# A change to a kernel

A Trainium2 kernel in Tile. Each change is traced through the code before it is run; then its result is given, and at the end why.

## The inputs

From the reference program:

~~~python
D_MODEL = 1024
BATCH = 1
SEQ = 1024
DEPTH = 2
DEC_BATCH = 8
DEC_SEQ = 16
PAST_LEN = 2048
CHUNK = 64
Q_BLOCK = 128
N_MIX_LAYERS = (DEPTH + 1) // 2
N_POOL_LAYERS = DEPTH // 2
A_DK = 128
A_DV = 128
A_HEADS = (D_MODEL // 2) // A_DV
A_W = A_HEADS * A_DK
B_DQK = 64
B_DV = 2 * B_DQK
B_HEADS = (D_MODEL // 2) // B_DV
B_W = B_HEADS * B_DV
IN_COLS = 4 * A_W + 3 * B_W
MIX_W = A_HEADS * A_DV + B_W
POOL_WINDOWS = (2, 4, 8, 16)
POOL_GROUP = D_MODEL // len(POOL_WINDOWS)
POOL_HIST = max(POOL_WINDOWS) - 1
D_FF = 256 * math.ceil(8 * D_MODEL / 3 / 256)
CONV_W = 3
NUM_BUCKETS = 32
MAX_DISTANCE = 128
DN_ALPHA = (2 * DEPTH) ** 0.25
DN_BETA = (8 * DEPTH) ** -0.25
LN_EPS = 1e-5
RMS_EPS = 1e-6
kernel_name = "hgrn2_diffattn_pool_convffn_stream"
_drawn_inputs = setup_inputs
def setup_inputs(seed: int = 0) -> dict:
    key = jax.random.key(seed)
    ks = jax.random.split(key, 24)
    nrm = lambda k, shape, s: jax.random.normal(k, shape, jnp.float32) * s
    return {
        "x_prompt": nrm(ks[0], (BATCH, SEQ, D_MODEL), 1.0),
        "x_sample": nrm(ks[1], (DEC_BATCH, DEC_SEQ, D_MODEL), 1.0),
        "cache_k": nrm(ks[2], (N_MIX_LAYERS, DEC_BATCH, PAST_LEN, B_HEADS, 2 * B_DQK), 1.0),
        "cache_v": nrm(ks[3], (N_MIX_LAYERS, DEC_BATCH, PAST_LEN, B_HEADS, B_DV), 1.0),
        "state_hgrn": nrm(ks[4], (N_MIX_LAYERS, DEC_BATCH, A_HEADS, A_DK, A_DV), 0.5),
        "state_pool": nrm(ks[5], (N_POOL_LAYERS, DEC_BATCH, POOL_HIST, D_MODEL), 1.0),
        "state_ffn_conv": nrm(ks[6], (DEPTH, DEC_BATCH, CONV_W - 1, D_FF), 1.0),
        "w_in_ab": nrm(ks[7], (N_MIX_LAYERS, D_MODEL, IN_COLS), D_MODEL ** -0.5),
        "w_out_ab": nrm(ks[8], (N_MIX_LAYERS, MIX_W, D_MODEL), DN_BETA * MIX_W ** -0.5),
        "lb_logits": nrm(ks[9], (N_MIX_LAYERS, A_W), 0.5),
        "hgrn_norm_g": 1.0 + nrm(ks[10], (N_MIX_LAYERS, A_W), 0.02),
        "diff_lambda": nrm(ks[11], (N_MIX_LAYERS, 4, B_DQK), 0.1),
        "diff_norm_g": 1.0 + nrm(ks[12], (N_MIX_LAYERS, B_DV), 0.02),
        "rel_bias": nrm(ks[13], (NUM_BUCKETS, B_HEADS), 0.2),
        "pool_w": nrm(ks[14], (N_POOL_LAYERS, len(POOL_WINDOWS), POOL_GROUP, POOL_GROUP), DN_BETA * POOL_GROUP ** -0.5),
        "pool_scale": 1.0 + nrm(ks[15], (N_POOL_LAYERS, D_MODEL), 0.02),
        "ffn_w_up": nrm(ks[16], (DEPTH, D_MODEL, 2 * D_FF), D_MODEL ** -0.5),
        "ffn_conv_w": nrm(ks[17], (DEPTH, CONV_W, D_FF), CONV_W ** -0.5),
        "ffn_conv_b": nrm(ks[18], (DEPTH, D_FF), 0.01),
        "ffn_w_down": nrm(ks[19], (DEPTH, D_FF, D_MODEL), DN_BETA * D_FF ** -0.5),
        "ln1_g": 1.0 + nrm(ks[20], (DEPTH, D_MODEL), 0.02),
        "ln1_b": nrm(ks[21], (DEPTH, D_MODEL), 0.01),
        "ln2_g": 1.0 + nrm(ks[22], (DEPTH, D_MODEL), 0.02),
        "ln2_b": nrm(ks[23], (DEPTH, D_MODEL), 0.01),
    }
def setup_inputs(seed=0):
    import zlib
    import numpy as np
    out = dict(_drawn_inputs(seed))
    spreads = {}
    factors = {'hgrn_norm_g': 8.0,
     'diff_norm_g': 8.0,
     'pool_scale': 8.0,
     'ffn_conv_b': 8.0,
     'ln1_b': 3.829,
     'ln2_b': 4.102}
    for name, (base, spread) in spreads.items():
        noise = np.random.default_rng([zlib.crc32(name.encode()), seed]).standard_normal(out[name].shape)
        drawn = base * np.exp(spread * noise) if base else spread * noise
        out[name] = __import__('jax').numpy.asarray(drawn.astype(out[name].dtype))
    for name, factor in factors.items():
        out[name] = (out[name] * factor).astype(out[name].dtype)
    return out
~~~

## The kernel

This version passes the check below. Parts that the changes do not touch are left out, as marked.

~~~python
import math
from contextlib import ExitStack
import numpy as np
import concourse.bass as bass
import concourse.tile as tile
from concourse import mybir
# ... lines 7 to 12 stand in the diff
AX = mybir.AxisListType
PSUM = bass.MemoryType.PSUM
DRAM = bass.MemoryType.DRAM
D = 1024
SEQ = 1024
NS = 8
TS = 16
NTOK = SEQ + NS * TS
NT = NTOK // 128
NPT = SEQ // 128
KD = D // 128
FF = 2816
NF = FF // 128
PAST = 2048
H = 4
DQ = 64
ALPHA = 4.0 ** 0.25
LAM_INIT = 0.8 - 0.6 * math.exp(0.0)
LN_EPS = 1e-5
RMS_EPS = 1e-6
WINDOWS = (2, 4, 8, 16)
HIST = 15
NEG = -1e30
# ... lines 36 to 41 stand in the diff
    nf = np.maximum(n, 1).astype(np.float32)
    large = 8 + (np.log(nf / np.float32(8)) / np.float32(math.log(16.0)) * np.float32(8)).astype(np.int32)
# ... lines 44 to 59 left out
    flips = np.zeros((128, 2, 128), np.float32)
# ... lines 61 to 74 left out
    band = np.zeros((128, 5, 4, 128), np.float32)
# ... lines 76 to 85 left out
        hs, hj = s // 15, s % 15
# ... lines 87 to 92 left out
def hybrid_stream_kernel(ctx: ExitStack, tc: tile.TileContext, i, o, k):
    nc = tc.nc
    ident_d = k["ident"]
    def pool_of(stack, name, bufs, **kw):
        return stack.enter_context(tc.tile_pool(name=name, bufs=bufs, reuse_waits="tile", **kw))
    per = pool_of(ctx, "per", 1)
    ps = pool_of(ctx, "ps", 8, space=PSUM)
    dr = ctx.enter_context(tc.tile_pool(name="dr", bufs=1, space=DRAM))
    wp = pool_of(ctx, "w", 4)
    ident = per.tile([128, 128], F32, name="ident")
    nc.scalar.dma_start(ident, ident_d)
# ... lines 104 to 111 stand in the diff
        nc.tensor.matmul(out, a, b, start=start, stop=stop, skip_group_check=True)
    def mm3(out, ah, al, bh, bl, first, last):
        mm(out, ah, bh, first, False)
        mm(out, ah, bl, False, False)
        mm(out, al, bh, False, last)
    def tr(out, in_, n=128):
        nc.tensor.matmul(out, in_, ident[:n, :n], is_transpose=True)
    def split(hi, lo, src, sub=None):
        nc.scalar.copy(hi, src)
        (sub or nc.vector).tensor_tensor(lo, src, hi, ALU.subtract)
    def raw_tile(name="raw"):
        return wp.tile([128, 1024], F32, tag="raw", name=name, bufs=3)
    def load_piece(src, shape):
        raw = raw_tile()
        pat = "p (a b) -> p a b"
        nc.sync.dma_start(raw.rearrange(pat, b=shape[1]), src)
        return split_piece(raw, shape)
    def split_piece(raw, shape):
        hi = wp.tile([128, 1024], F32R, tag="wh", name="hi")
        lo = wp.tile([128, 1024], F32R, tag="wl", name="lo")
        split(hi, lo, raw, nc.gpsimd)
        pat = "p (a b) -> p a b"
        return hi.rearrange(pat, b=shape[1]), lo.rearrange(pat, b=shape[1])
    def load_cols(w, c0):
        hs, ls = [], []
        for q in range(2):
            hi, lo = load_piece(w[:, 4 * q:4 * q + 4, c0:c0 + 256], (4, 256))
# ... lines 139 to 144 stand in the diff
            for q in range(4):
                tr(p[:, q, :], src[:, (j + q) * 128:(j + q + 1) * 128])
            split(xh[:, j:j + 4, t0:t0 + 128], xl[:, j:j + 4, t0:t0 + 128], p)
    def x_rows(t):
        if t < NPT:
            return i["x_prompt"][0, t * 128:(t + 1) * 128, :]
        return i["x_sample"].rearrange("b q d -> (b q) d")
# ... lines 152 to 161 stand in the diff
        nc.scalar.activation(acc_t, acc_t, AF.Identity, scale=st[:, 2:3], bias=st[:, 3:4])
        (g_eng or nc.vector).tensor_tensor(acc_t, acc_t, g_bc, ALU.mult)
        nc.gpsimd.tensor_tensor(acc_t, acc_t, b_bc, ALU.add)
    def add_res(acc_t, cs, p, sum_col, alpha=ALPHA):
        nc.vector.scalar_tensor_tensor(acc_t[:, cs], acc_t[:, cs], alpha, p, ALU.mult, ALU.add, accum_out=sum_col)
    def bcast(pool, src, tag, name, bufs=1):
        t = pool.tile([128, D], F32, tag=tag, name=name, bufs=bufs)
        nc.scalar.dma_start(t, src.partition_broadcast(128))
        return t
    def drain(g):
        for _ in g:
            pass
    def chain(*gens):
        for g in gens:
            yield from g
    def weave(main, side, per_step):
        due = 0.0
        for _ in main:
            due += per_step
            while due >= 1.0:
                due -= 1.0
                next(side, None)
# ... lines 184 to 186 left out
    t_scr = dr.tile([H, 384], F32, name="t_scr")
# ... lines 188 to 191 left out
    def tm_unit(w, t, out):
        a = t * 128
        for kk in range(KD):
            mm3(out, xh[:, kk, a:a + 128], xl[:, kk, a:a + 128], w[0][kk], w[1][kk], kk == 0, kk == KD - 1)
            if kk == 3:
                yield
    def tm_group(st, name, c0, j, before=None):
        w = load_cols(w_in, c0 + 256 * j)
        cs = slice(256 * j, 256 * j + 256)
        for t0 in range(0, NT, 3):
            sg = st.tile([128, 3, 256], F32, tag="sg", name="sg")
            for tt in range(3):
                if before:
# ... lines 205 to 217 stand in the diff
                op, os_ = (o["k_p"], o["k_s"]) if name == "bk" else (o["v_p"], o["v_s"])
                m = min(3, NPT - t0)
                nc.sync.dma_start(
                    op[0, 0].rearrange("(t p) h c -> p t (h c)", p=128)[:, t0:t0 + m, cs], sg[:, 0:m, :])
# ... lines 222 to 224 left out
    def fm_group(st, c0, which):
        wh, wl = load_cols(w_in, c0)
        for j in range(2):
            h = (c0 % 512) // 128 + j
            c = slice(j * 128, j * 128 + 128)
            z = st.tile([128, NTOK], F32, tag="fs", name="z", bufs=1)
            for (a, n) in CHUNKS:
# ... lines 232 to 238 left out
                yield
            def out_fm(tl, w):
                nc.sync.dma_start(fm_scr[:, :, w, h, :].rearrange("b p t -> p b t"),
                                  tl.rearrange("p (b t) -> p b t", t=128))
# ... lines 243 to 258 stand in the diff
        nc.scalar.dma_start(oneh, k["onehot"])
        pt = bank([H, 384], "pt")
# ... lines 261 to 289 stand in the diff
        lpp = ac.tile([1, 2, DQ], F32, name="lpp")
        nc.vector.tensor_tensor(lpp, lp[:, 0:4:2, :], lp[:, 1:4:2, :], ALU.mult)
        ls = ac.tile([1, 4], F32, name="ls")
# ... lines 293 to 300 left out
        nlam = ac.tile([128, 1], F32, name="nlam")
        nc.vector.tensor_copy(nlam, pl)
        comp = ac.tile([128, 2], F32, name="comp")
        nc.scalar.dma_start(comp, k["comp"])
# ... lines 305 to 310 stand in the diff
        def dup(n, h, g):
            assert (n, h // 2) in done
            dst = pa.tile([128, 4, 2, 2, DQ], F32, tag="dup", name="dup", bufs=2)
            hcs = slice((h % 2) * 128, (h % 2) * 128 + 128)
            src = tm_scr[n][h // 2][g * 512:(g + 1) * 512, hcs].rearrange("(t p) (c d) -> p t c d", p=128, c=2)
# ... lines 316 to 371 left out
                P = sa.tile([128, SEQ], F32, tag=f"P{c}", name="P", bufs=2 - c)
# ... lines 373 to 395 left out
                at = sa.tile([128, 4, 128], F32, tag="at", name="at", bufs=4)
# ... lines 397 to 406 left out
            junk = sa.tile([128, 128], F32, tag="junk", name="junk")
# ... lines 408 to 462 left out
            kt = sa.tile([128, H, 256], F32, tag="kt", name="kt", bufs=2)
# ... lines 464 to 577 left out
    def hgrn(hg, hc):
# ... lines 579 to 584 left out
        S = hc.tile([128, H, 128], F32, name="S")
# ... lines 586 to 598 left out
        def level_prep(bi, mi):
            B = blk[bi]
            q, P, kf, sf = B["q"], B["P"], B["k"], B["sf"]
            m = LEVELS[mi]
# ... lines 603 to 609 stand in the diff
            if m == 1:
# ... lines 611 to 621 left out
        def put(bi, mi):
            B = blk[bi]
            a, b = (B["k"], B["q"]) if mi == 7 else (B["qk", mi],) * 2
            p = bank([128, H, 128], "psc")
            for h in range(H):
                mm(p[:, h, :], a[:, h, :], b[:, h, :], True, True)
            nc.vector.copy_predicated(B["sc"], masks[:, mi:mi + 1, :].to_broadcast([128, H, 128]), p)
# ... lines 629 to 635 stand in the diff
            if bi == NPT:
# ... lines 637 to 640 left out
            nc.gpsimd.tensor_tensor(qb, qb, B["q"], ALU.mult)
            B.update(qb=qb, kb=kb, fl=fl)
        def edge_tr(bi):
            B = blk[bi]
# ... lines 645 to 655 stand in the diff
            B = blk.pop(bi)
            po = bank([128, H, 128], "po")
# ... lines 658 to 669 left out
        def outputs_streams(bi):
            B = blk.pop(bi)
# ... lines 672 to 685 stand in the diff
                            nc.tensor.matmul(po[32 * j:32 * j + 32, h, :],
# ... lines 687 to 693 stand in the diff
                    mm(pS, B["kt"][:, h, :], vb, True, True)
                    for b in range(4):
                        nc.vector.scalar_tensor_tensor(s0[:, b, :], s0[:, b, :], B["fl"][:, h, b0 + b:b0 + b + 1],
# ... lines 697 to 699 left out
            out_rows(bi, po)
        order = [NPT] + list(range(NPT))
        work = []
# ... lines 703 to 709 stand in the diff
                if w == 0:
# ... lines 711 to 722 left out
            if 0 <= n - LAG - 1 < len(work):
                bi, w = work[n - LAG - 1]
                if w == "e":
                    if bi == NPT:
                        yield from outputs_streams(bi)
# ... lines 728 to 860 stand in the diff
                for kk in range(KD):
                    mm3(p, w[0][:, kk, :], w[1][:, kk, :], xh[:, kk, a:a + n], xl[:, kk, a:a + n],
# ... lines 863 to 875 stand in the diff
                    p = up_mm(wa, c)
                    m = min(n, SEQ - a)
                    nc.scalar.copy(ext[:, 2 + a:2 + a + m], p[:, 0:m])
# ... lines 879 to 904 left out
                    order = [(part_a, c) for c in range(3)] + [(part_b, c) for c in range(3)]
# ... lines 906 to 913 stand in the diff
                        cs = slice(512 * j, 512 * j + 512)
                        p = bank([128, 512], "pd")
                        for n, (_, wd, gs) in enumerate(fs):
                            gh, gl = gs[t // 3]
                            mm3(p, gh[:, ts], gl[:, ts], wd[0][:, cs], wd[1][:, cs], n == 0, n == len(fs) - 1)
                        if fs[0][0] == 0:
                            nc.vector.scalar_tensor_tensor(acc[t][:, cs], acc[t][:, cs], ALPHA, p, ALU.mult, ALU.add)
                        elif finish is None:
                            nc.vector.tensor_tensor(acc[t][:, cs], acc[t][:, cs], p, ALU.add)
                        else:
                            add_res(acc[t], cs, p, sums[:, j:j + 1], 1.0)
                    if finish:
                        finish(t, sums)
                    yield
            pend = iter(())
            tail = []
            for f in range(NF):
                gs = {}
# ... lines 932 to 938 stand in the diff
                        next(pend, None)
# ... lines 940 to 953 stand in the diff
                for j in range(n // 128):
                    tr(p[:, j * 128:(j + 1) * 128], cst[:, c0 // 128 + j, :])
                r = cp.tile([18, 512], F32, tag="cst", name="r", bufs=1)
                nc.vector.tensor_copy(r[:, 0:n], p[:, 0:n])
# ... lines 958 to 1013 stand in the diff
                for j in range(2):
                    p = bank([n, 2, 256], "pu")
                    for gg in range(2):
# ... lines 1017 to 1023 left out
            def windows(t, terms):
                sums = sp.tile([128, 4], F32, tag="sums", name="sums")
                if t == 0:
                    nc.scalar.mul(acc[t], acc[t], ALPHA)
                for j in range(2):
                    p = bank([128, 2, 256], "py")
                    for gg in range(2):
# ... lines 1031 to 1037 left out
                        if t == 0:
                            nc.vector.scalar_tensor_tensor(acc[t][:, cs], p[:, gg, :], rc[:, g:g + 1], acc[t][:, cs],
                                                           ALU.mult, ALU.add, accum_out=sums[:, g:g + 1])
                    if t:
                        add_res(acc[t], slice(512 * j, 512 * j + 512), p.rearrange("p g c -> p (g c)"),
# ... lines 1043 to 1054 stand in the diff
                    a = min(n, NPT) * 128
                    us[n] = project(xh[:, :, a:a + 128], xl[:, :, a:a + 128], 128)
                if n == 1:
# ... lines 1058 to 1070 stand in the diff
        "ln1_g", "ln1_b", "ln2_g", "ln2_b"]
# ... lines 1072 to 1097 left out
~~~

## The check

Each version is built for the chip and then run in the instruction-level simulator with its race detector on. The run must end, and the outputs must be finite and agree with the reference within bounds. A version can fail by a data race, a semaphore race, a deadlock, NaN or inf, wrong values, a read of memory that it has not written, or a refusal by the build. The simulator fills memory that was never written with NaN and refuses most reads of bytes that still belong to an earlier tile. Tile gives a tile its slot at its first write; tiles of one tag take their slots in the order in which the code first writes them, while other ready work may be reordered; a deadlock over slots is found when the kernel is built.

## Change 1, to the kernel above

~~~diff
--- before.py
+++ after.py
@@ -7,6 +7,7 @@
 from concourse._compat import with_exitstack
 F32 = mybir.dt.float32
 F32R = mybir.dt.float32r
+BF16 = mybir.dt.bfloat16
 U8 = mybir.dt.uint8
 AF = mybir.ActivationFunctionType
 ALU = mybir.AluOpType
@@ -36,6 +37,8 @@
 CHUNKS = ((0, 384), (384, 384), (768, 384))
 LEVELS = (1, 2, 4, 8, 16, 32, 64)
 LAST = 3
+LATE = 3
+R1, R2, R3, R4, R5 = 84 / 54, 92 / 54, 1.8, 0.52, 1.5
 def rel_bucket(rel):
     base = np.where(rel > 0, 16, 0)
     n = np.abs(rel)
@@ -104,8 +107,13 @@
     eps = per.tile([128, 2], F32, name="eps")
     nc.vector.memset(eps[:, 0:1], LN_EPS)
     nc.vector.memset(eps[:, 1:2], RMS_EPS)
-    xh = per.tile([128, KD, NTOK], F32R, name="xh")
-    xl = per.tile([128, KD, NTOK], F32R, name="xl")
+    prm = [per.tile([128, NF, 20], F32, name=f"prm{l}") for l in range(2)]
+    junk_ln = per.tile([128, D], BF16, name="junk_ln")
+    def x_parts(stack):
+        xp = pool_of(stack, "xp", 1, side="right")
+        return [xp.tile([128, KD, NTOK], F32R, name=n) for n in ("xh", "xl")]
+    x1_s = ctx.enter_context(ExitStack())
+    xh, xl = x_parts(x1_s)
     def bank(shape, name):
         return ps.tile(shape, F32, tag="b", name=name)
     def mm(out, a, b, start, stop):
@@ -139,6 +147,13 @@
             hs += [hi[:, j] for j in range(4)]
             ls += [lo[:, j] for j in range(4)]
         return hs, ls
+    def load_up(l, c0):
+        return load_piece(i["ffn_w_up"][l].rearrange("(k p) c -> p k c", p=128)[:, :, c0:c0 + 128], (8, 128))
+    def load_dn(l, f):
+        raw = raw_tile()
+        nc.sync.dma_start(raw, i["ffn_w_down"][l, f * 128:(f + 1) * 128, :])
+        hi, lo = split_piece(raw, (1, 1024))
+        return hi[:, 0], lo[:, 0]
     def to_xt(src, t0):
         for j in range(0, KD, 4):
             p = bank([128, 4, 128], "pxt")
@@ -152,10 +167,10 @@
     def rms_scale(ss, n):
         nc.scalar.activation(ss, ss, AF.Sqrt, scale=1.0 / n, bias=eps[:ss.shape[0], 1:2])
         nc.vector.reciprocal(ss, ss)
-    def layer_norm(lnp, acc_t, sums, g_bc, b_bc, junk, g_eng=None):
+    def layer_norm(lnp, acc_t, sums, g_bc, b_bc, g_eng=None):
         st = lnp.tile([128, 4], F32, tag="lnst", name="st", bufs=2)
         nc.vector.tensor_scalar(st[:, 0:1], sums[:, 0:1], sums[:, 1:2], -1.0 / D, ALU.add, ALU.mult)
-        nc.scalar.activation(junk, acc_t, AF.Square, bias=st[:, 0:1], accum_out=st[:, 1:2])
+        nc.scalar.activation(junk_ln, acc_t, AF.Square, bias=st[:, 0:1], accum_out=st[:, 1:2])
         nc.scalar.activation(st[:, 2:3], st[:, 1:2], AF.Sqrt, scale=1.0 / D, bias=eps[:, 0:1])
         nc.vector.reciprocal(st[:, 2:3], st[:, 2:3])
         nc.vector.tensor_tensor(st[:, 3:4], st[:, 0:1], st[:, 2:3], ALU.mult)
@@ -205,13 +220,13 @@
                     before(t0 + tt)
                 p = bank([128, 256], "ptm")
                 yield from tm_unit(w, t0 + tt, p)
-                if name == "ag":
-                    nc.scalar.activation(sg[:, tt, :], p, AF.Silu)
-                elif tt % 2:
+                if tt % 2:
                     nc.scalar.copy(sg[:, tt, :], p)
                 else:
                     nc.vector.tensor_copy(sg[:, tt, :], p)
                 yield
+            if name == "ag":
+                nc.scalar.activation(sg, sg, AF.Silu)
             nc.sync.dma_start(
                 tm_scr[name][j][t0 * 128:(t0 + 3) * 128, :].rearrange("(t p) c -> p t c", p=128), sg)
             if name in ("bk", "bv"):
@@ -243,16 +258,16 @@
             if which == "q":
                 out_fm(z, 0)
                 continue
-            ks = st.tile([128, NTOK], F32, tag="ks", name="ks", bufs=1)
-            lf = st.tile([128, NTOK], F32, tag="lf", name="lf", bufs=1)
+            ks = st.tile([128, NTOK], F32, tag="lf", name="ks", bufs=1)
             nc.scalar.activation(ks, z, AF.Sigmoid, scale=-1.0)
             out_fm(ks, 2)
+            lf = st.tile([128, NTOK], F32, tag="lf", name="lf", bufs=1)
             nc.scalar.activation(lf, z, AF.Abs)
             nc.scalar.activation(lf, lf, AF.Exp, scale=-1.0)
             nc.scalar.activation(lf, lf, AF.Ln, bias=1.0)
             nc.vector.scalar_tensor_tensor(lf, z, 0.0, lf, ALU.min, ALU.subtract)
             out_fm(lf, 1)
-    def setup_bias(sa, ac):
+    def setup_table(sa):
         rb = sa.tile([32, H], F32, name="rb", tag="mx", bufs=4)
         nc.scalar.dma_start(rb, i["rel_bias"])
         oneh = sa.tile([32, 384], F32, name="oneh", tag="at", bufs=4)
@@ -261,29 +276,29 @@
         mm(pt, rb, oneh, True, True)
         tsb = sa.tile([H, 384], F32, name="tsb", tag="at", bufs=4)
         nc.vector.tensor_copy(tsb, pt)
-        nc.sync.dma_start(t_scr, tsb)
+        nc.scalar.dma_start(t_scr, tsb)
+    def setup_bias_loads(sa, pa):
         flips = sa.tile([128, 2, 128], F32, name="flips", tag="at", bufs=4)
         nc.scalar.dma_start(flips, k["flips"])
-        hk = sa.tile([128, H, 256], F32, name="hk", tag="P0")
+        hk = pa.tile([128, H, 256], F32, name="hk", tag="dup", bufs=2)
+        hs = sa.tile([128, 144], F32, name="hs", tag="at", bufs=4)
         for h in range(H):
             src = t_scr[h:h + 1, 0:256]
             nc.scalar.dma_start(hk[:, h, :], bass.AP(src.tensor, src.offset, [[1, 128], [1, 256]]))
-        bias = ac.tile([128, H, 256], F32, name="bias")
+            src = t_scr[h:h + 1, 112:272]
+            for c in range(2):
+                r0 = 32 * h + 16 * c
+                nc.scalar.dma_start(hs[r0:r0 + 16, :], bass.AP(src.tensor, src.offset, [[1, 16], [1, 144]]))
+        return flips, hk, hs
+    def setup_bias(bias, flips, hk, hs):
         for h in range(H):
             pb = bank([128, 256], "pb")
             mm(pb, flips[:, 0, :], hk[:, h, :], True, True)
             nc.vector.tensor_copy(bias[:, h, :], pb)
         nc.vector.memset(bias[0:64, :, 192:256], NEG)
-        hs = sa.tile([128, 144], F32, name="hs", tag="P0")
-        for h in range(H):
-            src = t_scr[h:h + 1, 112:272]
-            for c in range(2):
-                r0 = 32 * h + 16 * c
-                nc.scalar.dma_start(hs[r0:r0 + 16, :], bass.AP(src.tensor, src.offset, [[1, 16], [1, 144]]))
         pb = bank([128, 144], "pb")
         mm(pb, flips[:, 1, :], hs, True, True)
         nc.vector.tensor_copy(sbias, pb)
-        return bias
     def setup_lambda(ac):
         lp = ac.tile([1, 4, DQ], F32, name="lp")
         nc.scalar.dma_start(lp, i["diff_lambda"])
@@ -305,6 +320,23 @@
         coef = ac.tile([128, 1], F32, name="coef")
         nc.vector.scalar_tensor_tensor(coef, comp[:, 1:2], nlam, comp[:, 0:1], ALU.mult, ALU.add)
         return nlam, coef
+    def setup_conv(l):
+        r = raw_tile("r")
+        for q, c0 in enumerate(range(0, FF, 1024)):
+            n = min(1024, FF - c0)
+            a, cs = 32 * q, slice(c0, c0 + n)
+            nc.scalar.dma_start(r[a:a + 16, 0:n], i["state_ffn_conv"][l].rearrange("b j f -> (b j) f")[:, cs])
+            nc.scalar.dma_start(r[a + 16:a + 19, 0:n], i["ffn_conv_w"][l][:, cs])
+            nc.scalar.dma_start(r[a + 19:a + 20, 0:n], i["ffn_conv_b"][l:l + 1, cs])
+        yield
+        for q, c0 in enumerate(range(0, FF, 1024)):
+            a, m = 32 * q, min(8, (FF - c0) // 128)
+            pp = bank([128, m, 20], "pp")
+            for j in range(m):
+                nc.tensor.matmul(pp[:, j, :], r[a:a + 20, j * 128:(j + 1) * 128],
+                                 ident[a:a + 20, a:a + 20], is_transpose=True)
+            nc.vector.tensor_copy(prm[l][:, 8 * q:8 * q + m], pp)
+        yield
     def heads_prompt(sa, pa, bias, nlam, gb):
         head = {}
         live = {}
@@ -603,7 +635,7 @@
             g = 512 // (2 * m)
             def v2(x):
                 return x.rearrange("p h (b two j) -> p (h b) two j", two=2, j=m)
-            qk = hg.tile([128, H, 128], F32, tag="qk", name="qk", bufs=4)
+            qk = hg.tile([128, H, 128], F32, tag="qk", name="qk", bufs=6)
             vq, vP, vs = v2(qk), v2(P), v2(sf)
             nc.scalar.activation(vq[:, :, 1, :], vP[:, :, 1, :], AF.Exp)
             nc.gpsimd.tensor_tensor(vq[:, :, 1, :], vq[:, :, 1, :], v2(q)[:, :, 1, :], ALU.mult)
@@ -629,7 +661,7 @@
         def edge_prep(bi):
             B = blk[bi]
             qb = hg.tile([128, H, 128], F32, tag="qb", name="qb")
-            kb = hg.tile([128, H, 128], F32, tag="kb", name="kb", bufs=1)
+            kb = hg.tile([128, H, 128], F32, tag="kb", name="kb")
             nc.scalar.activation(qb, B["P"], AF.Exp)
             nc.scalar.activation(kb, B["sf"], AF.Exp)
             fl = hg.tile([128, H, 8], F32, tag="fl", name="fl")
@@ -645,11 +677,11 @@
             pk = bank([128, H, 128], "pk")
             for h in range(H):
                 tr(pk[:, h, :], B["kb"][:, h, :])
-            kt = hg.tile([128, H, 128], F32, tag="kt", name="kt", bufs=1)
+            kt = hg.tile([128, H, 128], F32, tag="kt", name="kt")
             nc.scalar.copy(kt, pk)
             B["kt"] = kt
         def out_rows(bi, po):
-            os_ = hg.tile([128, H, 128], F32, tag="os", name="os", bufs=1)
+            os_ = hg.tile([128, H, 128], F32, tag="os", name="os")
             nc.scalar.copy(os_, po)
             nc.sync.dma_start(oa_scr[bi * 128:(bi + 1) * 128, :], os_.rearrange("t h c -> t (h c)"))
         def outputs(bi):
@@ -672,14 +704,14 @@
             po = bank([128, H, 128], "po")
             for h in range(H):
                 mm(po[:, h, :], B["sc"][:, h, :], B["v"][:, h, :], True, False)
-                qe = hg.tile([128, 2, 4, 2, 16], F32, tag="qe", name="qe", bufs=1)
+                qe = hg.tile([128, 2, 4, 2, 16], F32, tag="qe", name="qe")
                 nc.gpsimd.memset(qe, 0.0)
                 qv = B["qb"][:, h, :].rearrange("p (j two q) -> p j two q", two=2, q=16)
                 nc.vector.tensor_copy(qe[:, 0, :, 0, :], qv[:, :, 0, :])
                 nc.vector.tensor_copy(qe[:, 1, :, 1, :], qv[:, :, 1, :])
                 for half in range(2):
                     b0 = 4 * half
-                    s0 = hg.tile([128, 4, 128], F32, tag="s0", name="s0")
+                    s0 = hg.tile([128, 4, 128], F32, tag="s0", name="s0", bufs=4)
                     nc.sync.dma_start(s0, i["state_hgrn"][0, b0:b0 + 4, h].rearrange("b k v -> k b v"))
                     for par in range(2):
                         for j in (2 * half, 2 * half + 1):
@@ -687,7 +719,7 @@
                                              qe[:, par, j].rearrange("p a q -> p (a q)"),
                                              s0[:, 2 * j + par - b0, :], start=False, stop=(par == 1),
                                              skip_group_check=True)
-                    vb = hg.tile([128, 4, 128], F32, tag="vb", name="vb", bufs=1)
+                    vb = hg.tile([128, 4, 128], F32, tag="vb", name="vb")
                     nc.vector.tensor_tensor(vb, B["v"][:, h:h + 1, :].to_broadcast([128, 4, 128]),
                                             vmask[:, b0:b0 + 4].unsqueeze(2).to_broadcast([128, 4, 128]), ALU.mult)
                     pS = bank([128, 4, 128], "pS")
@@ -703,7 +735,7 @@
         for bi in order:
             n = 4 if bi == NPT else 7
             work += [(bi, mi) for mi in range(n)] + [(bi, "e")]
-        LAG = 2
+        LAG = 3
         for n in range(len(work) + LAG + 1):
             if n < len(work):
                 bi, w = work[n]
@@ -728,133 +760,137 @@
                     else:
                         outputs(bi)
                     yield
-    mix = ctx.enter_context(ExitStack())
-    st = pool_of(mix, "st_tm", 3)
-    ac = pool_of(mix, "at_const", 1)
+    st = pool_of(x1_s, "st_tm", 3, side="right")
+    at_s = ctx.enter_context(ExitStack())
+    ac = pool_of(at_s, "at_const", 1)
     sbias = ac.tile([128, 144], F32, name="sbias")
     gb = ac.tile([128, 128], F32, name="gb")
-    with ExitStack() as x_s:
-        xp = pool_of(x_s, "xp", 3)
-        def bring_x(t):
-            xt = xp.tile([128, D], F32, tag="xt", name="xt")
-            nc.sync.dma_start(xt, x_rows(t))
-            to_xt(xt, t * 128)
-        bring_x(0)
-        drain(tm_group(st, "bq", 2048, 0, lambda t: bring_x(t + 1) if t + 1 < NT else None))
     with ExitStack() as pr_s:
         pa = pool_of(pr_s, "pa", 1)
         sa = pool_of(pr_s, "sa", 2)
-        nlam, coef = setup_lambda(ac)
-        nc.scalar.dma_start(gb, i["diff_norm_g"][0].partition_broadcast(128))
-        nc.vector.tensor_scalar(gb, gb, 1.0 - LAM_INIT, None, ALU.mult)
-        bias = setup_bias(sa, pa)
-        drain(chain(tm_group(st, "bk", 2560, 0), tm_group(st, "bv", 3072, 0)))
+        bias = pa.tile([128, H, 256], F32, name="bias")
+        setup = {}
+        def bring_x(t):
+            xt = sa.tile([128, D], F32, tag=f"P{int(t % 3 == 2)}", name="xt", bufs=2 - int(t % 3 == 2))
+            nc.sync.dma_start(xt, x_rows(t))
+            to_xt(xt, t * 128)
+        def first_steps(t):
+            if t + 1 < NT:
+                bring_x(t + 1)
+            if t == 2:
+                setup_table(sa)
+            if t == 3:
+                setup["lam"] = setup_lambda(ac)
+                nc.scalar.dma_start(gb, i["diff_norm_g"][0].partition_broadcast(128))
+                nc.vector.tensor_scalar(gb, gb, 1.0 - LAM_INIT, None, ALU.mult)
+            if t == 6:
+                setup["bias"] = setup_bias_loads(sa, pa)
+        def second_steps(t):
+            if t == 2:
+                setup_bias(bias, *setup["bias"])
+            if t in (4, 6):
+                setup[t] = setup_conv((t - 4) // 2)
+                next(setup[t])
+            if t in (6, 8):
+                next(setup[t - 2])
+        bring_x(0)
+        drain(chain(tm_group(st, "bq", 2048, 0, first_steps), tm_group(st, "bk", 2560, 0, second_steps),
+                    tm_group(st, "bv", 3072, 0)))
+        nlam, coef = setup["lam"]
         side = heads_prompt(sa, pa, bias, nlam, gb)
         weave(chain(tm_group(st, "bq", 2048, 1), tm_group(st, "bk", 2560, 1), tm_group(st, "bv", 3072, 1)),
-              side, 84 / 54)
-        weave(chain(tm_group(st, "ai", 1024, 0), tm_group(st, "ai", 1024, 1)), side, 92 / 36)
+              side, R1)
+        weave(chain(tm_group(st, "ai", 1024, 0), tm_group(st, "ai", 1024, 1), tm_group(st, "ag", 1536, 0)),
+              side, R2)
         drain(side)
-    with ExitStack() as sm_s:
-        stf = pool_of(sm_s, "st_fm", 1)
-        sc1 = pool_of(sm_s, "sc1", 1)
-        ss = pool_of(sm_s, "ss", 1)
-        side = streams(ss, sc1, coef, gb)
+    sc1 = pool_of(at_s, "sc1", 1)
+    ss = pool_of(at_s, "ss", 1)
+    running = streams(ss, sc1, coef, gb)
+    with ExitStack() as fm_s:
+        stf = pool_of(fm_s, "st_fm", 1)
         weave(chain(fm_group(stf, 0, "q"), fm_group(stf, 512, "f"), fm_group(stf, 256, "q"),
-                    fm_group(stf, 768, "f")), side, 290 / 72)
-        drain(side)
+                    fm_group(stf, 768, "f"), tm_group(st, "ag", 1536, 1)), running, R3)
+    x1_s.close()
     with ExitStack() as hg_s:
-        hc = pool_of(hg_s, "hc", 1)
-        hg = pool_of(hg_s, "hg", 2)
-        side = hgrn(hg, hc)
-        weave(chain(tm_group(st, "ag", 1536, 0), tm_group(st, "ag", 1536, 1)), side, 70 / 36)
-        drain(side)
-    mix.close()
-    accp = pool_of(ctx, "accp", 1, side="right")
-    acc = [accp.tile([128, D], F32, name=f"acc{t}") for t in range(NT)]
-    late = []
+        hc = pool_of(hg_s, "hc", 1, side="right")
+        hg = pool_of(hg_s, "hg", 2, side="right")
+        weave(hgrn(hg, hc), running, R4)
+    xh, xl = x_parts(ctx)
     with ExitStack() as ph:
-        sp = pool_of(ph, "so", 2)
+        so = pool_of(ph, "so", 2, side="right")
         w_out = i["w_out_ab"][0].rearrange("(k p) c -> p k c", p=128)
-        ga = sp.tile([128, 512], F32, name="ga", bufs=1)
+        ga = so.tile([128, 512], F32, name="ga", bufs=1)
         nc.scalar.dma_start(ga, i["hgrn_norm_g"][0].partition_broadcast(128))
-        sums = sp.tile([128, NT, 4], F32, name="sums", bufs=1)
         def heads_norm(t):
-            nc.sync.dma_start(acc[t], x_rows(t))
             rows = slice(t * 128, (t + 1) * 128)
-            ot = sp.tile([128, 8, 128], F32, tag="ot", name="ot", bufs=4)
-            gt = sp.tile([128, H, 128], F32, tag="gate", name="gt")
+            ot = so.tile([128, 8, 128], F32, tag="ot", name="ot", bufs=3)
+            gt = so.tile([128, H, 128], F32, tag="gate", name="gt")
             nc.sync.dma_start(ot[:, 0:4, :].rearrange("t h c -> t (h c)"), oa_scr[rows, :])
             nc.sync.dma_start(ot[:, 4:8, :].rearrange("t h c -> t (h c)"), ob_scr[rows, :])
             for j in range(2):
                 nc.sync.dma_start(gt[:, 2 * j:2 * j + 2, :].rearrange("t h c -> t (h c)"), tm_scr["ag"][j][rows, :])
-            s4 = sp.tile([128, H], F32, tag="ssa", name="s4")
-            junk = sp.tile([128, 128], F32, tag="junk", name="junk")
+            s4 = so.tile([128, H], F32, tag="ssa", name="s4")
             for h in range(H):
-                nc.scalar.activation(junk, ot[:, h, :], AF.Square, accum_out=s4[:, h:h + 1])
+                nc.scalar.activation(junk_ln[:, 0:128], ot[:, h, :], AF.Square, accum_out=s4[:, h:h + 1])
             rms_scale(s4, 128)
             nc.gpsimd.tensor_tensor(gt, gt, ga.rearrange("p (h c) -> p h c", h=H), ALU.mult)
             for h in range(H):
                 nc.vector.scalar_tensor_tensor(ot[:, h, :], ot[:, h, :], s4[:, h:h + 1], gt[:, h, :],
                                                ALU.mult, ALU.mult)
-            return ot
-        ots = {}
+            return ot.rearrange("t h c -> t (h c)")
+        def norm_tiles():
+            ots = {}
+            for t in range(NPT + 2):
+                if t < NPT:
+                    ots[t] = heads_norm(t)
+                    yield
+                if t >= 2:
+                    to_xt(ots.pop(t - 2), (t - 2) * 128)
+                    yield
+        w0 = load_cols(w_out, 0)
+        weave(norm_tiles(), running, R5)
+        w1 = load_cols(w_out, 256)
+        drain(running)
+        at_s.close()
+        accp = pool_of(ctx, "accp", 1)
+        acc = [accp.tile([128, D], F32, name=f"acc{t}") for t in range(NT)]
+        for t in range(NT):
+            nc.sync.dma_start(acc[t], x_rows(t))
+        sp = pool_of(ph, "sp", 2, side="right")
+        sums = sp.tile([128, NT, 4], F32, name="sums", bufs=1)
+        g_bc = bcast(sp, i["ln1_g"][0], "g", "g_bc")
+        b_bc = bcast(sp, i["ln1_b"][0], "bb", "b_bc")
+        def out_unit(w, t, j):
+            p = bank([128, 256], "po")
+            drain(tm_unit(w, t, p))
+            add_res(acc[t], slice(256 * j, 256 * j + 256), p, sums[:, t, j:j + 1])
+        for t in range(NT):
+            if t == 1:
+                last_ot = heads_norm(NPT)
+            if t == 5:
+                to_xt(last_ot, NPT * 128)
+            out_unit(w0, t, 0)
+        w2 = load_cols(w_out, 512)
+        for t in range(NT):
+            out_unit(w1, t, 1)
+        w3 = load_cols(w_out, 768)
         for t in range(3):
-            ots[t] = heads_norm(t)
-        to_xt(ots.pop(0).rearrange("t h c -> t (h c)"), 0)
-        w = load_cols(w_out, 0)
+            out_unit(w2, t, 2)
         for t in range(NT):
             if t + 3 < NT:
-                ots[t + 3] = heads_norm(t + 3)
-            if t + 1 < NT:
-                to_xt(ots.pop(t + 1).rearrange("t h c -> t (h c)"), (t + 1) * 128)
-            p = bank([128, 256], "po")
-            drain(tm_unit(w, t, p))
-            add_res(acc[t], slice(0, 256), p, sums[:, t, 0:1])
-        w = load_cols(w_out, 256)
-        for t in range(NT):
-            p = bank([128, 256], "po")
-            drain(tm_unit(w, t, p))
-            add_res(acc[t], slice(256, 512), p, sums[:, t, 1:2])
-        ws = [load_cols(w_out, 512), load_cols(w_out, 768)]
-        g_bc = bcast(sp, i["ln1_g"][0], "g", "g_bc")
-        b_bc = bcast(sp, i["ln1_b"][0], "bb", "b_bc")
-        for t in range(NT):
-            for j in range(2):
-                p = bank([128, 256], "po")
-                drain(tm_unit(ws[j], t, p))
-                add_res(acc[t], slice(512 + 256 * j, 768 + 256 * j), p, sums[:, t, 2 + j:3 + j])
+                out_unit(w2, t + 3, 2)
+            if t + 3 == NT - 1:
+                first = [load_up(0, 0), load_up(0, FF)]
+            out_unit(w3, t, 3)
             nc.vector.tensor_tensor(sums[:, t, 0:2], sums[:, t, 0:2], sums[:, t, 2:4], ALU.add)
-            junk = sp.tile([128, D], F32, tag="junkl", name="junk", bufs=1)
-            layer_norm(sp, acc[t], sums[:, t], g_bc, b_bc, junk)
-            if t >= 2:
-                to_xt(acc[t - 2], (t - 2) * 128)
-        late = [NT - 2, NT - 1]
-    def conv_ffn(l, last, late):
+            layer_norm(sp, acc[t], sums[:, t], g_bc, b_bc, nc.gpsimd if t % 2 else None)
+            if t >= LATE:
+                to_xt(acc[t - LATE], (t - LATE) * 128)
+    def conv_ffn(l, last, late, first, ahead):
         with ExitStack() as ph:
             fp = pool_of(ph, f"fp{l}", 1)
             cp = pool_of(ph, f"fc{l}", 2)
-            w_up = i["ffn_w_up"][l].rearrange("(k p) c -> p k c", p=128)
-            w_dn = i["ffn_w_down"][l]
-            prm = fp.tile([128, NF, 20], F32, name="prm")
             cst = fp.tile([128, NF, 18], F32, name="cst")
-            pp = bank([128, NF, 20], "pp")
-            for c0 in range(0, FF, 1024):
-                n = min(1024, FF - c0)
-                cs = slice(c0, c0 + n)
-                r = cp.tile([20, 1024], F32, tag="ext", name="r", bufs=1)
-                nc.scalar.dma_start(r[0:16, 0:n], i["state_ffn_conv"][l].rearrange("b j f -> (b j) f")[:, cs])
-                nc.scalar.dma_start(r[16:19, 0:n], i["ffn_conv_w"][l][:, cs])
-                nc.scalar.dma_start(r[19:20, 0:n], i["ffn_conv_b"][l:l + 1, cs])
-                for j in range(n // 128):
-                    tr(pp[:, c0 // 128 + j, :], r[:, j * 128:(j + 1) * 128], 20)
-            nc.vector.tensor_copy(prm, pp)
-            def load_up(c0):
-                return load_piece(w_up[:, :, c0:c0 + 128], (8, 128))
-            def load_dn(f):
-                raw = raw_tile()
-                nc.sync.dma_start(raw, w_dn[f * 128:(f + 1) * 128, :])
-                hi, lo = split_piece(raw, (1, 1024))
-                return hi[:, 0], lo[:, 0]
             def up_mm(w, c):
                 a, n = CHUNKS[c]
                 p = bank([128, n], "pu")
@@ -863,13 +899,12 @@
                         kk == 0, kk == KD - 1)
                 return p
             def up(f, gs):
-                wa = load_up(f * 128)
-                wb = load_up(FF + f * 128)
+                wa, wb = first if f == 0 else (load_up(l, f * 128), load_up(l, FF + f * 128))
                 ext = cp.tile([128, 2 + SEQ + NS * 18], F32, tag="ext", name="ext", bufs=1)
                 exs = ext[:, 2 + SEQ:].rearrange("p (b q) -> p b q", q=18)
                 nc.gpsimd.memset(ext[:, 0:2], 0.0)
-                nc.gpsimd.tensor_copy(exs[:, :, 0:2], prm[:, f, 0:16].rearrange("p (b j) -> p b j", j=2))
-                cw = [prm[:, f, 16 + j:17 + j] for j in range(4)]
+                nc.gpsimd.tensor_copy(exs[:, :, 0:2], prm[l][:, f, 0:16].rearrange("p (b j) -> p b j", j=2))
+                cw = [prm[l][:, f, 16 + j:17 + j] for j in range(4)]
                 cvs = {}
                 def part_a(c):
                     a, n = CHUNKS[c]
@@ -906,8 +941,8 @@
                 for fn, c in order:
                     fn(c)
                     yield
-            def down(fs, finish=None):
-                for t in range(NT):
+            def down(fs, tiles=range(NT), finish=None):
+                for t in tiles:
                     ts = slice((t % 3) * 128, (t % 3) * 128 + 128)
                     sums = cp.tile([128, 2], F32, tag="sums", name="sums")
                     for j in range(2):
@@ -932,7 +967,7 @@
                 u = up(f, gs)
                 for s in range(6):
                     next(u)
-                    if f == 0 and s in (1, 3) and late:
+                    if f == 0 and s in (1, 2, 3) and late:
                         t = late.pop(0)
                         to_xt(acc[t], t * 128)
                     for _ in range(1 + s % 2):
@@ -940,14 +975,16 @@
                 drain(u)
                 drain(pend)
                 if f < NF - LAST:
-                    pend = down([(f, load_dn(f), gs)])
+                    pend = down([(f, load_dn(l, f), gs)])
                 else:
                     pend = iter(())
                     tail.append((f, gs))
-            tail = [(f, load_dn(f), gs) for f, gs in tail]
+                if f in ahead:
+                    ahead[f]()
             g_bc = bcast(cp, i["ln2_g"][l], "ext", "g_bc", 1)
             b_bc = raw_tile("b_bc")
             nc.scalar.dma_start(b_bc, i["ln2_b"][l].partition_broadcast(128))
+            tail = [(f, load_dn(l, f), gs) for f, gs in tail]
             for c0 in range(0, FF, 512):
                 n = min(512, FF - c0)
                 p = bank([18, 512], "pc")
@@ -958,56 +995,66 @@
                 nc.sync.dma_start(o["conv_p"][l, 0, :, c0:c0 + n], r[0:2, 0:n])
                 nc.sync.dma_start(o["conv_s"][l].rearrange("b j f -> (b j) f")[:, c0:c0 + n], r[2:18, 0:n])
             def finish(t, sums):
-                layer_norm(cp, acc[t], sums, g_bc, b_bc, raw_tile("junk"))
+                layer_norm(cp, acc[t], sums, g_bc, b_bc)
                 if last:
                     if t < NPT:
                         nc.sync.dma_start(o["y_p"][0, t * 128:(t + 1) * 128, :], acc[t])
                     else:
                         nc.sync.dma_start(o["y_s"].rearrange("b q d -> (b q) d"), acc[t])
-                elif t >= 2:
-                    to_xt(acc[t - 2], (t - 2) * 128)
-            drain(down(tail, finish))
-    def pool_mixer(late):
+                elif t >= LATE:
+                    to_xt(acc[t - LATE], (t - LATE) * 128)
+            drain(down(tail[:1], range(NT - 3, NT)))
+            drain(down(tail, range(NT - 3), finish))
+            if "end" in ahead:
+                ahead["end"]()
+            drain(down(tail[1:], range(NT - 3, NT), finish))
+    def load_bands(pool, j0, n):
+        band = pool.tile([128, n, 4, 128], F32R, name=f"band{j0}")
+        for j in range(0, n, 2):
+            m = min(2, n - j)
+            raw = raw_tile()
+            nc.sync.dma_start(raw[:, 0:512 * m], k["band"][:, j0 + j:j0 + j + m].rearrange("p a g t -> p (a g t)"))
+            nc.vector.tensor_copy(band[:, j:j + m].rearrange("p a g t -> p (a g t)"), raw[:, 0:512 * m])
+        return band
+    def load_pool_weights():
+        sc_bc = raw_tile("sc_bc")
+        nc.sync.dma_start(sc_bc, i["pool_scale"][0].partition_broadcast(128))
+        ws = []
+        for gp in range(2):
+            raw = raw_tile()
+            rv = raw.rearrange("p (g k c) -> p g k c", g=2, k=2)
+            nc.sync.dma_start(rv, i["pool_w"][0, 2 * gp:2 * gp + 2].rearrange("g (k p) c -> p g k c", p=128))
+            for gg in range(2):
+                g = 2 * gp + gg
+                nc.vector.scalar_tensor_tensor(
+                    rv[:, gg], rv[:, gg], 1.0 / WINDOWS[g],
+                    sc_bc[:, 256 * g:256 * g + 256].unsqueeze(1).to_broadcast([128, 2, 256]), ALU.mult, ALU.mult)
+            hi, lo = split_piece(raw, (4, 256))
+            ws += [([hi[:, 2 * gg + kk] for kk in range(2)], [lo[:, 2 * gg + kk] for kk in range(2)])
+                   for gg in range(2)]
+        return ws
+    def pool_mixer(late, band, ws):
         with ExitStack() as ph:
             pw = pool_of(ph, "wpl", 1)
             sp = pool_of(ph, "spl", 2)
-            band = pw.tile([128, 5, 4, 128], F32R, name="band")
-            for j in range(0, 5, 2):
-                m = min(2, 5 - j)
-                raw = raw_tile()
-                nc.sync.dma_start(raw[:, 0:512 * m], k["band"][:, j:j + m].rearrange("p a g t -> p (a g t)"))
-                nc.vector.tensor_copy(band[:, j:j + m].rearrange("p a g t -> p (a g t)"), raw[:, 0:512 * m])
-            sc_bc = raw_tile("sc_bc")
-            nc.sync.dma_start(sc_bc, i["pool_scale"][0].partition_broadcast(128))
-            ws = []
-            for gp in range(2):
-                raw = raw_tile()
-                rv = raw.rearrange("p (g k c) -> p g k c", g=2, k=2)
-                nc.sync.dma_start(rv, i["pool_w"][0, 2 * gp:2 * gp + 2].rearrange("g (k p) c -> p g k c", p=128))
-                for gg in range(2):
-                    g = 2 * gp + gg
-                    nc.vector.scalar_tensor_tensor(
-                        rv[:, gg], rv[:, gg], 1.0 / WINDOWS[g],
-                        sc_bc[:, 256 * g:256 * g + 256].unsqueeze(1).to_broadcast([128, 2, 256]), ALU.mult, ALU.mult)
-                hi, lo = split_piece(raw, (4, 256))
-                ws += [([hi[:, 2 * gg + kk] for kk in range(2)], [lo[:, 2 * gg + kk] for kk in range(2)])
-                       for gg in range(2)]
+            g_bc = bcast(pw, i["ln1_g"][1], "g", "g_bc")
+            b_bc = raw_tile("b_bc")
+            nc.scalar.dma_start(b_bc, i["ln1_b"][1].partition_broadcast(128))
             rc = pw.tile([128, 4], F32, name="rc")
             nc.scalar.dma_start(rc, k["rcnt"])
-            g_bc = bcast(pw, i["ln1_g"][1], "g", "g_bc")
-            b_bc = bcast(pw, i["ln1_b"][1], "b", "b_bc")
-            hist = raw_tile("hist")
-            nc.sync.dma_start(hist[0:120, :], i["state_pool"][0].rearrange("b j d -> (b j) d"))
+            nc.sync.dma_start(o["pool_p"][0, 0], acc[NPT - 1][128 - HIST:128, :])
+            for b in range(NS):
+                nc.sync.dma_start(o["pool_s"][0, b], acc[NT - 1][16 * b + 1:16 * b + 16, :])
             hh = pw.tile([128, KD, 120], F32R, name="hh")
             hl = pw.tile([128, KD, 120], F32R, name="hl")
-            for j in range(0, KD, 4):
-                p = bank([128, 4, 120], "ph")
-                for q in range(4):
-                    tr(p[:, q, :], hist[0:120, (j + q) * 128:(j + q + 1) * 128], 120)
-                split(hh[:, j:j + 4], hl[:, j:j + 4], p)
-            nc.sync.dma_start(o["pool_p"][0, 0], acc[NPT - 1][128 - HIST:128, :])
-            for b in range(NS):
-                nc.sync.dma_start(o["pool_s"][0, b], acc[NPT][16 * b + 1:16 * b + 16, :])
+            def bring_history():
+                hist = raw_tile("hist")
+                nc.sync.dma_start(hist[0:120, :], i["state_pool"][0].rearrange("b j d -> (b j) d"))
+                for j in range(0, KD, 4):
+                    p = bank([128, 4, 120], "ph")
+                    for q in range(4):
+                        tr(p[:, q, :], hist[0:120, (j + q) * 128:(j + q + 1) * 128], 120)
+                    split(hh[:, j:j + 4], hl[:, j:j + 4], p)
             def project(fh, fl, n):
                 uh = sp.tile([n, D], F32R, tag="uh", name="uh", bufs=3)
                 ul = sp.tile([n, D], F32R, tag="ul", name="ul", bufs=3)
@@ -1043,12 +1090,17 @@
                                 sums[:, j:j + 1])
                 if t == 0:
                     nc.vector.tensor_tensor(sums[:, 0:2], sums[:, 0:2], sums[:, 2:4], ALU.add)
-                layer_norm(sp, acc[t], sums, g_bc, b_bc, raw_tile("junk"), nc.gpsimd)
+                layer_norm(sp, acc[t], sums, g_bc, b_bc, nc.gpsimd)
             us = {}
             for n in range(NT + 1):
-                if late and n in (1, 2):
+                if late and n in (1, 2, 3):
                     t = late.pop(0)
                     to_xt(acc[t], t * 128)
+                if n == 4:
+                    bring_history()
+                    band_s = load_bands(pw, 3, 2)
+                if n == 6:
+                    first = [load_up(1, 0), load_up(1, FF)]
                 if n == NPT:
                     us[n] = project(hh, hl, 120)
                 else:
@@ -1058,13 +1110,21 @@
                     windows(0, [(band[:, 0], us[0])])
                 elif 1 < n <= NPT:
                     windows(n - 1, [(band[:, 1], us[n - 1]), (band[:, 2], us[n - 2])])
-                if n >= 3:
-                    to_xt(acc[n - 3], (n - 3) * 128)
-            windows(NPT, [(band[:, 3], us[NT]), (band[0:120, 4], us[NPT])])
-    conv_ffn(0, False, late)
-    late = [NT - 2, NT - 1]
-    pool_mixer(late)
-    conv_ffn(1, True, [NT - 2, NT - 1])
+                if n > LATE:
+                    to_xt(acc[n - 1 - LATE], (n - 1 - LATE) * 128)
+            windows(NPT, [(band_s[:, 0], us[NT]), (band_s[0:120, 1], us[NPT])])
+        return first
+    pool_s = ctx.enter_context(ExitStack())
+    bands_p = pool_of(pool_s, "bands", 1)
+    got = {}
+    def ahead_bands():
+        got["band"] = load_bands(bands_p, 0, 3)
+    def ahead_weights():
+        got["ws"] = load_pool_weights()
+    conv_ffn(0, False, list(range(NT - LATE, NT)), first, {2: ahead_bands, "end": ahead_weights})
+    first = pool_mixer(list(range(NT - LATE, NT)), got["band"], got["ws"])
+    pool_s.close()
+    conv_ffn(1, True, list(range(NT - LATE, NT)), first, {})
 _INS = ["x_prompt", "x_sample", "cache_k", "cache_v", "state_hgrn", "state_pool", "state_ffn_conv",
         "w_in_ab", "w_out_ab", "lb_logits", "hgrn_norm_g", "diff_lambda", "diff_norm_g", "rel_bias",
         "pool_w", "pool_scale", "ffn_w_up", "ffn_conv_w", "ffn_conv_b", "ffn_w_down",
~~~

### Trace

1. Hunks in order.
 - `BF16`, `LATE = 3` and the weave rates `R1`..`R5` are new.
 - `per` gains `prm0`, `prm1`, `junk_ln`. `xh`/`xl` move to a right-side pool, opened twice through `x_parts`.
 - `load_up`/`load_dn` are hoisted, and `layer_norm` loses its `junk` argument.
 - The "ag" Silu acts on the whole `sg`; `ks` and `lf` share tag "lf".
 - Bias setup is split in three, with `hk` on tag "dup" and `hs` on "at". `setup_conv` fills `prm` from a raw tile.
 - hgrn: `qk` 6 slots, `kb`, `kt`, `os`, `qe`, `vb` 2, `s0` 4, `LAG` 3.
 - The phase order and pool stacks are rewritten, and `streams` runs across three phases.
 - The out projection is pipelined, the conv tail is split, bands and pool weights are loaded early, and `first` is prefetched.

2. Do the pool stacks stay last-in first-out? Right side: `xp`, `st_tm`, both closed by `x1_s.close()`; `hc`, `hg` closed by `hg_s`; then `xp` on `ctx`, `so`, `sp`, with `ph` closing `sp` and then `so`. Left side: `at_const`, `pa`/`sa` closed, `sc1`, `ss`, `st_fm` closed, `at_s.close()`, `accp`, `bands`, with the conv and mixer pools above and closed first. `drain(running)` stands before `at_s.close()`. Both stacks hold.

3. Do the functions see the second `xh`/`xl`? `xh, xl = x_parts(ctx)` rebinds the names in the same function scope, so `to_xt` and `tm_unit` read the new tiles. All projections from the first pair end before `x1_s.close()`.

4. First group. `bring_x(0)`, then `first_steps(t)` brings t+1 before unit t. The tags are P0 with 2 slots and, for t = 2, 5, 8, P1 with 1, which matches `bufs=2 - c` and shape `[128, SEQ]`. The table is stored at t = 2, and `t_scr` is read at t = 6. `hk` is 1024 floats, as `dup` is. `hs` rows 32h+16c for h 0..3, c 0..1 fill all 128 partitions. "at" holds `oneh`, `tsb`, `flips`, `hs`: four slots. `setup_bias` at t = 2 of "bk" writes `bias` and `sbias` before `heads_prompt` starts.

5. `setup_conv`: at t = 4 raw #1 is filled, at t = 6 raw #2, then `next(setup[4])` transposes #1; at t = 8 #2 is transposed. Can two held raws starve `load_cols`? The "bv" `load_cols` comes after t = 8, so no load meets both. Rows: a = 0, 32, 64; 16+3+1 = 20 rows all written; widths 1024, 1024, 768. `ident[a:a+20, a:a+20]` starts on the same partition as `r[a:a+20]`, which the tile-position rule of the Trainium skill's "TensorE: Matmul & The Clock Gate" wants. Each q has its own bank, so row tiles do not share one. m = 8, 8, 6 fills 22 entries of `prm[l]`.

6. `junk_ln` is BF16 with `accum_out` in F32. Only ScalarE writes it, and nothing reads it. The skill's ScalarE tables page says that the accumulator adds the fp32 results, so the narrow output does not reach the sum. SBUF takes a 2-byte write.

7. `ks`/`lf` on one slot: sigmoid writes `ks`, `out_fm(ks, 2)` reads it, then `lf` is first written from `z`. No later printed line reads `ks`. The Silu over `sg` precedes the store, and all three subtiles have been written.

8. hgrn with LAG 3. Work: NPT takes indices 0-4, block 0 5-12, block 1 13-20. NPT's outputs come at n = 4+4 = 8, before block 1 starts at 13; block 0's outputs come at n = 16, before block 2 at 21. Two slots suffice if loads happen at `w == 0`; those loads are left out. `qk` made at n is used at n+3: four live, six slots. `kb` and `kt` live within one block's edge and output. PSUM banks held over yields by `streams` are not printed.

9. Is `ob_scr` complete for `heads_norm`? `norm_tiles` takes t < 8 only, and those rows belong to the drained prompt heads. Tile 8 comes after `drain(running)`. `ot` has 3 slots: heads_norm(0), (1), (2), then tile 0 is consumed before heads_norm(3). `last_ot` at t = 1 is transposed at t = 5, before `out_unit(w0, 8, 0)`.

10. Weight slots, 4 of wh and wl: w0 ab, w1 cd, w2 ab after w0's last unit, w3 cd after w1's. `first` is loaded at t = 5, just after `out_unit(w2, 8, 2)`, so ab is free. `to_xt(acc[t-3])` overwrites columns of tile t-3, for which w2 and w3 have been used. Last trip t = 8 sends tile 5; 6, 7, 8 are late.

11. Conv f = 0: late tiles go after s = 1, 2, 3. Chunk 2 (tiles 6-8) must be read at s = 4 or later, which holds for an interleaved order a0 b0 a1 b1 a2 b2. The order for f = 0 is left out; the old version likewise had tile 8 written at s = 3.

12. Tail: `down(tail[:1], 6..8)` adds f = 19; tiles 0..5 get all three with `finish`; tiles 6..8 then get f = 20, 21 with sums over the full value. Each term is counted once. Slots: wa21 s0, wb21 s1, d19 s2, d20 s3, d21 s0; pool weights take s1 and, since d19's last read is emitted before "end", s2. Raw: `b_bc` keeps one, `sc_bc` another, and the two gp raws share the third in turn. No cycle.

13. Mixer: late at n = 1, 2, 3 comes before project(6) at n = 6 and before windows(6) at n = 7. `to_xt(acc[n-4])` follows windows(n-4) for n = 4 to 9. History at n = 4 precedes n = 8. `band_s[:, 0]` and `[0:120, 1]` are bands 3 and 4. `first` at n = 6 takes s3 and s0. The `pool_p` and `pool_s` stores are emitted before any window changes acc 7 or 8.

14. Space in the mixer, in bytes: x 73728, acc 36864, w 45056, bands 6144, `band_s` 4096, `g_bc` 4096, hh/hl 7680, uh/ul 24576, ident 512, eps 8, prm 3520, junk_ln 2048 = 208328, plus about 200 of small tiles. The limit is near 212992, so the printed tiles fit. The stream phase: `per` grows 5568, `st_fm` shrinks 4608, a net 960; its total cannot be formed. The norm phase swaps 18432 for about 18496.

15. Weighing. No certain fault appears. The riskiest new access is the pool weights' reuse of d19's slot while the last tiles still need `tail[1:]`; it is closed by `drain(down(tail, range(NT - 3), finish))` standing before `ahead["end"]()`. What remains is unseen space in the attention phases and unseen bank holds. The forecast is that the version passes.

Verdict before the run: it passes the check (chance of passing: 79 in 100).

### Result

The version passed the check.

## Why change 1 passed

A near version was refused by the build:

~~~text
ValueError: Not enough space for pool "st_fm" with 13.5 kb per partition, max_allocated=0 in MemoryType.SB. There was 9.09375 kb per partition left
  Pool allocated at kernel.py:99
  line 1159, in kernel: hybrid_stream_kernel(tc, ins, outs, consts)
~~~

From that version to this one (the hunks that bear on the fault; 13 others are left out):

~~~diff
--- before.py
+++ after.py
@@ -258,8 +259,8 @@
                 out_fm(z, 0)
                 continue
-            ks = st.tile([128, NTOK], F32, tag="ks", name="ks", bufs=1)
-            lf = st.tile([128, NTOK], F32, tag="lf", name="lf", bufs=1)
+            ks = st.tile([128, NTOK], F32, tag="lf", name="ks", bufs=1)
             nc.scalar.activation(ks, z, AF.Sigmoid, scale=-1.0)
             out_fm(ks, 2)
+            lf = st.tile([128, NTOK], F32, tag="lf", name="lf", bufs=1)
             nc.scalar.activation(lf, z, AF.Abs)
             nc.scalar.activation(lf, lf, AF.Exp, scale=-1.0)
@@ -823,5 +824,5 @@
         def heads_norm(t):
             rows = slice(t * 128, (t + 1) * 128)
-            ot = so.tile([128, 8, 128], F32, tag="ot", name="ot", bufs=4)
+            ot = so.tile([128, 8, 128], F32, tag="ot", name="ot", bufs=3)
             gt = so.tile([128, H, 128], F32, tag="gate", name="gt")
             nc.sync.dma_start(ot[:, 0:4, :].rearrange("t h c -> t (h c)"), oa_scr[rows, :])
@@ -830,7 +831,6 @@
                 nc.sync.dma_start(gt[:, 2 * j:2 * j + 2, :].rearrange("t h c -> t (h c)"), tm_scr["ag"][j][rows, :])
             s4 = so.tile([128, H], F32, tag="ssa", name="s4")
-            junk = so.tile([128, 128], F32, tag="junk", name="junk")
             for h in range(H):
-                nc.scalar.activation(junk, ot[:, h, :], AF.Square, accum_out=s4[:, h:h + 1])
+                nc.scalar.activation(junk_ln[:, 0:128], ot[:, h, :], AF.Square, accum_out=s4[:, h:h + 1])
             rms_scale(s4, 128)
             nc.gpsimd.tensor_tensor(gt, gt, ga.rearrange("p (h c) -> p h c", h=H), ALU.mult)
~~~

The place that the message names is SBUF in the feature-major phase, where `sc1`, `ss`, `st_tm`, `xh`/`xl` and `st_fm` are live together. Each `[128, NTOK]` F32 tile takes 1152 × 4 = 4608 bytes, 4.5 KiB.

The near version gave `z`, `ks` and `lf` a tag each: 3 × 4.5 = 13.5 kb, the size in the message, against 9.09375 kb left. Here `ks` takes `tag="lf"`, so the pool needs 9.0 kb. No printed hunk changes a pool opened earlier; if the left-out hunks do not either, 0.09375 kb, 96 bytes, should remain.

Sharing is sound because `out_fm(ks, 2)` is the last printed read of `ks` and stands before the first write of `lf`, which is computed from `z`. Tile makes that write wait for the slot.

The norm phase is likely tighter still, with about 32 bytes to spare. `so` replaces `st_tm` and `st_fm` (9216 + 9216 = 18432 bytes) with 2048 + 3 × 4096 + 2 × 2048 + 64 = 18496, if each `ssa` slot pads to 32 bytes. With `bufs=4` and `junk` it would need 23616, more than the 18528 available; not run, since `st_fm` was refused first.

The deciding rule, that a pool must fit in what is left, comes from the message.

On a chip. No chip run of this version is shown, and a pass in the simulator leaves that open.

The trace in hindsight. Step 7 covers the sharing: it orders the last read of `ks` before the first write of `lf`. Step 14 counted the net growth rightly (5568 − 4608 = 960) but said "its total cannot be formed"; the near message supplies what was missing, 9.09375 kb left against 9.0 needed. Its 18432 and 18496 also recount, as does the mixer sum, 208328. Step 15 ranked the reuse of d19's slot above this space margin, though it kept unseen space as a doubt. Step 8 rested on left-out loads and step 11 on a left-out order. The pass settles for the build and the simulator the open doubts about space, bank holds and that order.

To carry over. When a change adds permanent tiles and runs phases together, add up each phase where the most pools are live; where two tiles are put on one tag to fit, check that the last read of the first precedes the first write of the second.
